# A change to a kernel

A Trainium2 kernel in raw Bass. Each change is traced through the code before it is run; then its result is given, and at the end why.

## The inputs

From the reference program:

~~~python
D_MODEL = 2048
BATCH = 1
SEQ = 256
DEPTH = 1
LRU_WIDTH = 2560
LRU_HEADS = 20
LRU_HEAD_DIM = LRU_WIDTH // LRU_HEADS
LRU_CONV = 4
LRU_CONV_LEFT = 2
LRU_C = 8.0
CONV_WIDTH = 2048
CONV_GROUPS = 16
SHORT_CONV = 3
SHORT_CONV_LEFT = 1
D_FF = 4 * D_MODEL
ALPHA = float((2 * DEPTH) ** 0.25)
BETA = float((8 * DEPTH) ** -0.25)
LN_EPS = 1e-5
SPLIT_SIZES = (LRU_WIDTH, CONV_WIDTH, CONV_WIDTH, CONV_WIDTH, D_MODEL, D_MODEL)
SPLIT_POINTS = tuple(int(v) for v in np.cumsum(SPLIT_SIZES)[:-1])
IN_COLS = int(sum(SPLIT_SIZES))
_first_inputs = first_inputs
_narrow_inputs = first_inputs
HEAD_DIM = 64
A_HEADS = 8
A_WIDTH = A_HEADS * HEAD_DIM
DILATED_PAIRS = ((128, 1), (512, 4), (2048, 16))
B_WIDTH = 512
CONV_WIDTH_2 = 31
C_Q_HEADS = 16
C_KV_HEADS = 2
C_WIDTH = C_Q_HEADS * HEAD_DIM
C_WINDOW = 128
MIX_WIDTH = A_WIDTH + B_WIDTH + C_WIDTH
IN_WIDTH = sum(IN_WIDTHS)
D_FF_2 = -(-(8 * D_MODEL) // (3 * 256)) * 256
BLOCK = 128
EPS = 1e-6
def setup_inputs(seed=0):
    out = dict(first_inputs(seed))
    for name, value in second_inputs(seed + 1).items():
        if name != "x":
            out[name + "_2"] = value
    return out
def setup_inputs(seed=0):
    import zlib
    import numpy as np
    out = dict(_drawn_inputs(seed))
    spreads = {}
    factors = {'mlp_b2': 8.0,
     'norm1_g_2': 8.0,
     'w_in_2': 8.0,
     'a_q_g_2': 8.0,
     'a_k_g_2': 8.0,
     'conv_w_2': 8.0,
     'conv_b_2': 200.0,
     'conv_ln_g_2': 200.0,
     'conv_ln_b_2': 200.0,
     'c_q_g_2': 8.0,
     'c_k_g_2': 8.0,
     'c_sinks_2': 21.434,
     'w_out_2': 8.0,
     'norm2_g_2': 8.0,
     'w_gate_2': 8.0,
     'w_up_2': 8.0,
     'w_down_2': 8.0}
    for name, (base, spread) in spreads.items():
        noise = np.random.default_rng([zlib.crc32(name.encode()), seed]).standard_normal(out[name].shape)
        drawn = base * np.exp(spread * noise) if base else spread * noise
        out[name] = __import__('jax').numpy.asarray(drawn.astype(out[name].dtype))
    for name, factor in factors.items():
        out[name] = (out[name] * factor).astype(out[name].dtype)
    return out
~~~

## The kernel

This version passes the check below. Parts that the changes do not touch are left out, as marked.

~~~python
from contextlib import ExitStack
import numpy as np
import concourse.bass as bass
from concourse import mybir
P = 128
S = 256
D = 2048
LRU_W, LRU_HEADS = 2560, 20
CONV_W = 2048
D_FF = 4 * D
D_FF2 = 5632
A_HEADS, C_HEADS, C_KV, HD = 8, 16, 2, 64
# ... lines 13 to 17 left out
SN = 4
# ... lines 19 to 43 left out
class Steps:
    def __init__(self, eng, sem):
        self.eng, self.sem, self.base, self.n = eng, sem, 0, 0
# ... lines 47 to 50 left out
    def need(self, n=None):
        self.eng.wait_ge(self.sem, self.base + (self.n if n is None else n))
    def enter(self, i, per):
        self.before, self.per = self.base + self.n, per
# ... lines 55 to 60 left out
def ds(a, n):
    return slice(a, a + n) if isinstance(a, int) else bass.ds(a, n)
def build(nc, x_in, prm_in, const_in, w8, w10, out):
    with ExitStack() as ctx:
        def sb(name, shape, dt=F32, where=ctx):
            return where.enter_context(nc.sbuf_tensor(name, shape, dt))
        def sem(name):
            return ctx.enter_context(nc.semaphore(name))
# ... lines 69 to 75 left out
        def in_turn(name, size, *phases):
            made = [region(*tensors) for tensors in phases]
            sb(name, [P, size])
            return made
        (series, _, b3), (hh,), (mx, x_res), (res, bconv, probs, probs_t, vt), (_, squares2) = in_turn(
            "region_h", HT * 2 * S,
            [("series", [P, 3, 2 * HT], F32), ("low_h", [P, 16 * 2 * S - 6 * HT], F32),
             ("b3", [P, SN, S], F32)],
            [("hh", [P, HT, 2 * S], F32R)],
            [("mx", [P, KT, 2 * S], F32R), ("x_res", [P, 2, SN, S], F32)],
            [("res", [P, KT, S], F32),
             ("bconv", [P, 4, S], F32),
             ("probs", [P, 3, 2, 3 * P], F32),
             ("probs_t", [P, 2, 2, 3 * P], F32),
             ("vt", [P, 2, 5, P], F32)],
            [("res_kept", [P, KT, S], F32), ("squares2", [P, KT, S], F32)])
        (v32,), (m32,), (squares,), (mixc,), (ff,) = in_turn(
            "region_g", KT * S,
            [("v32", [P, KT, S], F32)],
            [("m32", [P, KT, S], F32)],
# ... lines 96 to 102 stand in the diff
             ("tt", [P, 2, SN, S], F32)],
            [("vv", [P, KT, 2 * S], F32R)],
# ... lines 105 to 111 stand in the diff
            [("uf", [P, SN, S], F32), ("uu", [P, SN, 2 * S], F32R)],
            [("hid", [P, 2, SN, S], F32), ("gap", [P, 3 * S], F32),
             ("rms", [P, S], F32)],
            [("bpad", [P, 4, S + 32], F32)],
            [("bsq", [P, 4, S], F32), ("bmean", [P, S], F32), ("bsdev", [P, S], F32), ("bpart", [P, 2, S], F32)])
        by_halves = hid[:, :, :, :].rearrange("p a (t j) s -> p a t (j s)", t=2)
        half = sb("half", [P, SN, S])
        prm = sb("prm", [P, NPARAM])
        const = sb("const", [P, NCONST])
        ident, masks = const[:, 0:P], const[:, P:P + 768].rearrange("p (m n) -> p m n", m=2)
        pair_ones = const[:, 896:898]
        ones = sb("ones", [P, P])
        eps = sb("eps", [P, 3])
# ... lines 125 to 127 left out
        akt = bug[:, 4:8, :]
# ... lines 129 to 142 left out
        rsum = sb("rsum", [P, 3, 2, 2])
        sink = sb("sink", [P, 3, 2, 2])
        GA = ctx.enter_context(nc.psum_tensor("ps_a", [P, SN, 512], F32))
# ... lines 146 to 172 left out
        norm_var, norm_sd, norm_scale, norm_tok0, norm_tok1, norm_turned, norm_kept, norm_kept1 = (
            [sem(f"{k}{n}") for n in range(2)]
            for k in ("ln_var", "ln_sd", "ln_scale", "ln_tok0_", "ln_tok1_", "ln_turned", "ln_kept",
                      "ln_kept1_"))
        first_hi, first_lo = sem("first_hi"), sem("first_lo")
        first_kept, first_kept1 = sem("first_kept"), sem("first_kept1")
        ff_made, ff_hi, ff_lo, res_seed = sem("ff_made"), sem("ff_hi"), sem("ff_lo"), sem("res_seed")
        nsq, nvar, nsd = ([sem(f"{k}{n}") for n in range(4)] for k in ("norm_sq", "norm_var", "norm_sd"))
        bg_made, bg_sig, b_made = sem("bg_made"), sem("bg_sig"), sem("b_made")
        b_sum, b_mean, b_cent, b_sq, b_var, b_sd, b_norm, b_silu = (
            sem(n) for n in ("b_sum", "b_mean", "b_cent", "b_sq", "b_var", "b_sd", "b_norm", "b_silu"))
        tok_sum, tok_root, tok_ready = sem("tok_sum"), sem("tok_root"), sem("tok_ready")
        head_sq, head_var, head_sd, head_norm, head_turned, head_kept, v_kept = (
# ... lines 186 to 193 stand in the diff
        rms_ready = sem("rms_ready")
        gate_sum, gate_act = sem("gate_sum"), sem("gate_act")
        tile_done, tile_out = sem("tile_done"), sem("tile_out")
        out_done = sem("out_done")
        XX_H1, XX_N1, XX_N2 = range(3)
        Q0 = 142
        HEADS_END = (4, 12, 20, 28, 36)
        V_END, MIX_AT = 44, 44
        PAIRS = [(cqt[:, t, :], ckt[:, 0, :], 4, 1) for t in range(8)] + [(aqt[:, t, :], akt[:, t, :], t, 0) for t in range(4)]
        PAIRS_AT, EVERY = 16, 3
        B_MEAN_AT, B_VAR_AT = 45, 48
        MIX_PIECES = ([(0, p) for p in range(4, 8)] + [(1, p) for p in range(4, 8)]
                      + [(s, p) for p in (0, 2, 3, 1) for s in range(2)])
# ... lines 207 to 215 left out
        def mixed(n):
            return mix_tile(n + 8 if n < 8 else n - 8)
        def pair_at(m, late):
            n, rest = divmod(m - PAIRS_AT - late, EVERY)
            return n if rest == 0 and 0 <= n < len(PAIRS) else None
        block = ctx.enter_context(nc.Block())
        @block.sync
        def _(sp):
# ... lines 224 to 228 left out
            for b in range(8):
                if b >= 4:
                    sp.wait_ge(lo_even if b % 2 == 0 else lo_odd, 1 + (b - 4) // 2)
                sp.dma_start(zz[:, 2 * b:2 * b + 2, :], x_in[:, 2 * b:2 * b + 2, :]).then_inc(x_loaded[b], 16)
# ... lines 233 to 283 left out
        def _(pe):
# ... lines 285 to 293 left out
            def strip(q, e, group, src, kt, need, per=8, gates_of=None, gates_in=None, nout=SN, free=None,
                      free_bank=None, r0=0, ks=None, at=0, turns=True):
                tiles = [(k, j) for k in ks or range(kt) for j in range(nout)]
                main = per if gates_of is None else per - 2
                if free is not None:
                    free()
                for p, first in enumerate(range(0, len(tiles), main)):
                    r = (p + r0) % 4
                    piece = q + (p + r0) // 4
                    in_turn = list(enumerate(tiles[first:first + main]))
                    def high(order, needed, end):
                        hi_ready(piece, r)
                        for o, (k, j) in order:
                            if j == 0:
                                needed(k)
                            if k == 0 and free_bank is not None:
# ... lines 310 to 313 left out
                    def low(needed, end):
                        lo_ready(piece, r)
                        for o, (k, j) in in_turn:
# ... lines 317 to 321 left out
                    if p % 2 == 0 or not turns:
                        high(sorted(in_turn, key=lambda o: o[1][1]) if free_bank is not None and p == 0 else in_turn,
                             need, False)
                        last = low(nothing, True)
                    else:
                        low(need, False)
                        last = high(in_turn, nothing, True)
                    if gates_of is not None:
                        last = gate_pair(gates_of, e, gates_in, p, r)
                    last.then_inc(pe_piece, 1)
            def gate_pair(s, e, group, g, r):
# ... lines 333 to 338 left out
                for kind in range(2):
                    cols = slice((8 + kind) * P, (9 + kind) * P)
                    dst, hd = group[:, g % 4, kind * S:kind * S + S], g // 2
                    nc.tensor.matmul(dst, w_hi[:, r, cols], uu[:, hd, 0:S], start=True, stop=False)
                    nc.tensor.matmul(dst, w_hi[:, r, cols], uu[:, hd, S:2 * S], start=False, stop=False)
                    last = nc.tensor.matmul(dst, w_lo[:, r, cols], uu[:, hd, 0:S], start=False, stop=True)
# ... lines 345 to 359 left out
            for _ in range(11):
                nc.tensor.matmul(GA[:, 0, :], zero[:, 0:1].to_broadcast([P, P]), zero[:, 0:1].to_broadcast([P, 2 * S]),
# ... lines 362 to 376 left out
            def token_pieces(pieces, banks, src, kt, need, apart=None, begun=False):
                for q, r, _ in pieces:
                    piece_ready(q, r)
                in_turn = [(run, t, r, run is runs[-1]) for _, r, runs in pieces for run in runs for t in range(2)]
                if apart is not None:
                    in_turn.sort(key=lambda o: o[1])
                for o, ((k, to, at, n), t, r, ends) in enumerate(in_turn):
# ... lines 384 to 387 left out
                    dst = banks[:, t, to:to + n]
                    nc.tensor.matmul(dst, x_hi, hi, start=k == 0 and not begun, stop=False)
                    nc.tensor.matmul(dst, x_hi, lo, start=False, stop=False)
                    last = nc.tensor.matmul(dst, x_lo, hi, start=False, stop=k == kt - 1)
                    if t == 1 and ends:
                        last.then_inc(pe_piece, 1)
                    elif apart is not None and o == len(in_turn) // 2 - 1:
                        last.then_inc(apart, 1)
            def by_token(q, banks, src, kt, need, per=8, nout=SN, beside=None, apart=None, begun=False):
# ... lines 397 to 406 left out
                single = len(pieces) if apart is None else len(pieces) - 2
                for p in range(single):
                    if beside is not None:
                        beside(4 * (q - Q0) + p)
                    token_pieces(pieces[p:p + 1], banks, src, kt, need, begun=begun)
                if apart is not None:
                    token_pieces(pieces[single:], banks, src, kt, need, apart)
            def keep_busy(passes, bank):
                for _ in range(passes):
                    nc.tensor.matmul(bank, zero[:, 0:1].to_broadcast([P, P]), zero[:, 0:1].to_broadcast([P, 2 * S]),
                                     start=True, stop=True)
            def turn_merged(i):
                pe.wait_ge(merged, i + 1)
                for j in range(SN):
                    for t in range(2):
                        last = nc.tensor.transpose(GB[:, j // 2, (j % 2) * S + t * P:(j % 2) * S + t * P + P],
                                                   by_halves[:, 1, t, j * P:j * P + P], ident)
                last.then_inc(m_turned, 1)
            def merge_strips(i):
# ... lines 426 to 431 left out
                by_token(q + 4, GB[:, 2:4, :], vv, KT, need_v)
# ... lines 433 to 448 left out
            def residual(s):
                pe.wait_ge(x_back[s], 16)
                for t in range(2):
                    for j in range(SN):
                        last = nc.tensor.matmul(WO_BANKS[s][:, t, j * P:j * P + P], x_res[:, s % 2, j, t * P:t * P + P], ident,
# ... lines 454 to 465 left out
            def turn_normed(n, b):
# ... lines 467 to 473 left out
                for t, made in enumerate((norm_tok0[n], norm_tok1[n])):
                    pe.wait_ge(made, b + 1)
                    for j in range(SN):
                        last = nc.tensor.transpose(normed_tile(b, j)[:, t * P:t * P + P], zt[:, t, b, j * P:j * P + P], ident)
# ... lines 478 to 503 left out
            def turn_seed(b):
# ... lines 505 to 507 left out
                for j in range(SN):
                    for t in range(2):
                        last = nc.tensor.transpose(W2_BANKS[2 + b % 2][:, t, j * P:j * P + P],
                                                   res[:, SN * b + j, t * P:t * P + P], ident)
# ... lines 512 to 546 left out
            def rms_beside(n, at, need, ready, src, bank):
                def need_and_sum(k):
                    need(k)
                    if k == at:
# ... lines 551 to 553 left out
                        if n == 2:
                            for blk in range(2):
                                last = nc.tensor.matmul(GB[:, 1, 2 * blk:2 * blk + 2], src[:, 0, blk * P:blk * P + P],
# ... lines 557 to 563 left out
            pe.wait_ge(const_in_sem, 16)
            def turn_heads(x):
                pe.wait_ge(head_norm, x + 1)
                for j in range(SN if x else 1):
                    for t in range(2):
                        bank = 2 * (x % 2 == 0) + j // 2
                        last = nc.tensor.transpose(GB[:, bank, (j % 2) * S + t * P:(j % 2) * S + t * P + P],
                                                   hnb[:, t, j * P:j * P + P], ident)
                last.then_inc(head_turned, 1)
            def scores(n):
                qt, kt_, _, _ = PAIRS[n]
                if n in (0, 4, 8):
                    pe.wait_ge(head_kept, {0: 2, 4: 3, 8: 5}[n])
                if n == 0:
# ... lines 578 to 585 stand in the diff
                    pe.wait_ge(b_sd, 1)
                for hd in range(2):
                    part = slice(64 * hd, 64 * hd + 64)
                    nc.tensor.matmul(GA[:, hd, 0:P], qt[part, 0:P], kt_[part, 0:P], start=True, stop=True)
# ... lines 590 to 596 stand in the diff
                    pe.wait_ge(mix_lo, n - 1)
                for hd in range(2):
                    for c in range(3):
                        cols = slice(c * P, c * P + P)
                        last = nc.tensor.transpose(GA[:, 2 + hd, cols], probs[:, n % 3, hd, cols], ident)
# ... lines 602 to 639 stand in the diff
                if m == B_MEAN_AT:
                    pe.wait_ge(score_out, 10)
                    pe.wait_ge(b_part, 1)
                    column_sum(bpart[:, 0, :], b_sum, GA[:, 1, 0:S])
                if m == B_VAR_AT:
                    pe.wait_ge(score_out, 11)
                    pe.wait_ge(b_part, 2)
                    column_sum(bpart[:, 0, :], b_var, GA[:, 1, 0:S])
            pe.wait_ge(strip_out, outs(E_IN2 + 1))
            by_token(Q0, GB[:, 2:4, :], xx, KT, nothing, nout=2, beside=beside)
            pe.wait_ge(nsd[2], 1)
            pe.wait_ge(tok_root, 1)
            by_token(Q0 + 1, GB[:, 0:2, :], xx, KT, nothing, beside=beside)
# ... lines 653 to 661 left out
            def need_mix(k):
# ... lines 663 to 665 left out
                else:
                    n = k - 8 if k >= 8 else k + 8
                    pe.wait_ge(mix_hi, n + 1)
                    pe.wait_ge(mix_lo, n + 1)
            def narrow_piece(m, banks, p):
                q, r = Q0 + m // 4, m % 4
                tiles = [(2 * p + o // SN, o % SN, slice(o * P, o * P + P)) for o in range(8)]
                hi_ready(q, r)
                if p == 4:
                    for j in range(0, SN, 2):
                        nc.tensor.matmul(banks[:, j // 2, :], w_hi[:, r, 0:P], zero[:, 0:1].to_broadcast([P, 2 * S]),
                                         start=True, stop=False)
                for half_at in (0, S):
                    for k, j, cols in tiles:
                        if half_at == 0 and j == 0:
                            need_mix(k)
                        nc.tensor.matmul(banks[:, j // 2, (j % 2) * S:(j % 2) * S + S], w_hi[:, r, cols],
                                         mix_tile(k)[:, half_at:half_at + S], start=False, stop=False)
                lo_ready(q, r)
                for k, j, cols in tiles:
                    last = nc.tensor.matmul(banks[:, j // 2, (j % 2) * S:(j % 2) * S + S], w_lo[:, r, cols],
# ... lines 687 to 693 left out
            strip(157, E_MIX + 2, GA, mix_tile, KT, nothing, free=lambda: pe.wait_ge(mix_lo, 12))
# ... lines 695 to 703 left out
            strip(161, E_FF2, GA, x2, KT, rms_beside(3, 14, need_n2, lambda: pe.wait_ge(strip_out, outs(E_FF2)),
                                                   squares2, GB[:, 1, 0:S]), free=out_before(E_FF2))
            strip(163, E_FF2 + 1, GB, x2, KT, nothing, free=lambda: pe.wait_ge(nsd[3], 1))
            with pe.Fori(0, 9) as i:
                q, e = 6 * i + 165, 6 * i + E_FF2 + 2
                strip(q, e, GA, x2, KT, nothing, free=out_before(e))
                down(q + 2, e + 1, i, 1)
                strip(q + 4, e + 5, GB, x2, KT, nothing, free=out_before(e + 5))
            strip(219, E_FF2 + 56, GA, x2, KT, nothing, free=out_before(E_FF2 + 56))
            strip(221, E_FF2 + 57, GB, x2, KT, nothing, free=out_before(E_FF2 + 57))
# ... lines 714 to 716 left out
            for r in (2, 3):
                hi_ready(226, r)
                lo_ready(226, r)
                for j in range(SN):
                    for k in (2 * r - 4, 2 * r - 3):
                        cols = slice((k % 2 * SN + j) * P, (k % 2 * SN + j) * P + P)
                        x_hi, x_lo = ff[:, 4 + k, 0:S], ff[:, 4 + k, S:2 * S]
                        nc.tensor.matmul(GB[:, j, 0:S], w_hi[:, r, cols], x_hi, start=k == 0, stop=False)
                        nc.tensor.matmul(GB[:, j, 0:S], w_hi[:, r, cols], x_lo, start=False, stop=False)
                        last = nc.tensor.matmul(GB[:, j, 0:S], w_lo[:, r, cols], x_hi, start=False, stop=k == 3)
# ... lines 727 to 729 left out
        def _(act):
# ... lines 731 to 743 left out
            def hi_of(dst, src, made, n, done):
                act.wait_ge(made, n)
                act.activation(dst, src, ACT.Copy).then_inc(done, 1)
            for b in range(8):
                act.wait_ge(x_loaded[b], 16)
                act.activation(xx[:, 2 * b:2 * b + 2, 0:S], zz[:, 2 * b:2 * b + 2, :], ACT.Copy).then_inc(x_high, 1)
# ... lines 750 to 755 left out
            hi_of(uu[:, :, 0:S], uf[:, :, :], u_made, 1, u_hi)
# ... lines 757 to 759 left out
            def of_r(dst, s, function, way):
                for hd in range(SN):
                    c = way * HT + hd - 4 + 4 * s
                    last = act.activation(dst[:, way, hd, :], gates[:, hd, way, 0, :], function,
                                          scale=decay[:, ds(c, 1)])
                return last
            def three(s, q, e, odd, conv, wide):
                main, other = (GA, GB) if odd else (GB, GA)
                for g in range(8):
# ... lines 769 to 773 left out
                    hd, way = g // 2, g % 2
                    for kind, name in enumerate(("b_a", "b_x")):
                        last = act.activation(gates[:, hd, way, kind, :], other[:, g % 4, kind * S:kind * S + S],
                                              ACT.Sigmoid, bias=prm[:, ds(COL[name] + way * HT + hd - 4 + 4 * s, 1)])
# ... lines 778 to 781 left out
                of_r(aa, s, ACT.Exp, 0)
                split(q + 3, 1)
                of_r(aa, s, ACT.Exp, 1).then_inc(a_ready, 1)
                split(q + 3, 2)
                of_r(tt, s, ACT.Tanh, 0)
                split(q + 3, 3)
                of_r(tt, s, ACT.Tanh, 1).then_inc(tanh_ready, 1)
# ... lines 789 to 791 left out
                for way in range(2):
                    last = act.activation(gates[:, :, way, 0, :], aa[:, way, :, :], ACT.Square)
                last.then_inc(sq_ready, 1)
                split(q + 4, 1)
                if conv:
                    hi_of(uu[:, :, 0:S], uf[:, :, :], u_made, s + 1, u_hi)
# ... lines 798 to 801 left out
                act.activation(tt[:, :, :, :], tt[:, :, :, :], ACT.Sqrt, scale=-1.0).then_inc(root_ready, 1)
                splits(q + 5, N8, (1, 2, 3))
                splits(q + 6, wide, (0, 1, 2))
                hi_of(hh[:, ds(4 * s - 4, 4), 0:S], gates[:, :, 0, 0, :], h_sum, s, h_hi)
# ... lines 806 to 811 left out
            def v_hi(b):
                if b == 0:
                    act.wait_ge(h_lo, 6)
                hi_of(vv[:, 4 * b:4 * b + 4, 0:S], v32[:, 4 * b:4 * b + 4, :], vg_made, min(b + 1, 3), vg_hi)
# ... lines 816 to 862 left out
            def keep_sums(s):
                act.wait_ge(pe_piece, 4 * (68 + 2 * s))
                act.activation(zt[:, :, s, :], WO_BANKS[s], ACT.Copy).then_inc(z_kept, 1)
# ... lines 866 to 877 left out
            def normalise(n, b):
# ... lines 879 to 882 left out
                act.activation(zt[:, 0, b, :], zt[:, 0, b, :], ACT.Identity, scale=rstd[:, 0:1], bias=shift0[:, 0:1]
# ... lines 884 to 931 left out
            def gained_hi(dst, b, gain):
                for j in range(SN):
                    last = act.activation(dst[:, ds(4 * b + j, 1), 0:S], res[:, ds(4 * b + j, 1), :], ACT.Copy,
                                          scale=prm[:, ds(COL[gain] + j + 4 * b, 1)])
                last.then_inc(xx_hi, 1)
            def res_square(n, b):
                act.activation((squares if n == 2 else squares2)[:, ds(4 * b, 4), :], res[:, ds(4 * b, 4), :], ACT.Square).then_inc(nsq[n], 1)
# ... lines 939 to 941 left out
            for t in range(2):
# ... lines 943 to 945 left out
                act.activation(zt[:, t, 3, :], GA[:, 2 + t, :], ACT.Copy).then_inc(z_kept, 1)
# ... lines 947 to 949 left out
            def keep_seed(b):
                act.wait_ge(seed_turned, b + 1)
                act.activation(zt[:, :, b, :], W2_BANKS[2 + b % 2], ACT.Copy).then_inc(seed_kept, 1)
            def mlp(i, first=False, last=False):
                q, e = 8 * i + 74, 2 * i + E_MLP
                for k in range(2):
# ... lines 956 to 959 left out
                    hi_of(ff[:, 4 * k:4 * k + 4, 0:S], hid[:, k, :, :], ff_made, 2 * i + k + 1, ff_hi)
# ... lines 961 to 1001 left out
            def exps(n):
                act.wait_ge(peak_ready, n + 1)
                b = n % 3
                for hd in range(2):
                    for blk, cols in ((0, slice(0, P)), (1, slice(P, 3 * P))):
                        last = act.activation(probs[:, b, hd, cols], probs[:, b, hd, cols], ACT.Exp,
                                              bias=negm[:, b, blk, hd:hd + 1], accum_out=rsum[:, b, blk, hd:hd + 1])
                if PAIRS[n][3]:
                    for hd in range(2):
                        c = COL["sinks"] + n + 8 * hd
                        last = act.activation(sink[:, b, :, hd], negm[:, b, :, hd], ACT.Exp, bias=prm[:, c:c + 1])
                last.then_inc(exp_done, 1)
            def turned_probs(n):
                act.wait_ge(pt_psum, n + 1)
                if n >= 2:
                    act.wait_ge(o_psum, n - 1)
                act.activation(probs_t[:, n % 2, :, :], GA[:, 2:4, 0:3 * P], ACT.Copy).then_inc(pt_out, 1)
            def head_squares(x):
                act.wait_ge(pe_piece, 4 * Q0 + HEADS_END[x])
                act.activation(hsq[:, :, 0:P] if x == 0 else hsq[:, :, :], heads_of(x), ACT.Square).then_inc(head_sq, 1)
# ... lines 1022 to 1025 left out
            def keep_heads(x):
                act.wait_ge(head_turned, x + 1)
                if x == 0:
                    act.activation(ckt[:, 0, :], GB[:, 2, 0:S], ACT.Copy, scale=gqk[:, 1:2]).then_inc(head_kept, 1)
                else:
                    dst = (cqt[:, 0:4, :], cqt[:, 4:8, :], aqt[:, :, :], akt)[x - 1]
                    src = heads_of(x).rearrange("p b (j s) -> p (b j) s", j=2)
                    act.activation(dst, src, ACT.Copy, scale=gqk[:, 0:1] if x == 4 else 1.0).then_inc(head_kept, 1)
            def keep_values(end, tiles, banks):
                act.wait_ge(pe_piece, 4 * Q0 + end)
                act.wait_ge(tok_ready, 1)
                for blk in range(2):
                    last = act.activation(vt[:, blk, tiles, :].rearrange("p n c -> p (n c)"), banks[:, blk, :], ACT.Copy,
                                          scale=tok_r[:, blk, 0:1])
                last.then_inc(v_kept, 1)
            def beside(m):
                if m == V_END:
# ... lines 1043 to 1049 stand in the diff
                if m in HEADS_END:
                    if m == HEADS_END[0]:
                        keep_values(m, slice(4, 5), GB[:, 2:4, P:2 * P])
                    head_squares(HEADS_END.index(m))
                if m - 3 in HEADS_END:
                    keep_heads(HEADS_END.index(m - 3))
                n = pair_at(m, 1)
                if n is not None:
                    exps(n)
                if m - 1 in HEADS_END:
                    head_roots(HEADS_END.index(m - 1))
                if m == 2:
                    act.wait_ge(bg_made, 1)
                    act.activation(bug[:, 4:8, :], bug[:, 4:8, :], ACT.Sigmoid).then_inc(bg_sig, 1)
# ... lines 1064 to 1072 stand in the diff
                                   ).then_inc(b_sd, 1)
                if m == B_VAR_AT + 3:
                    act.wait_ge(b_norm, 1)
                    act.activation(bconv[:, :, :], bconv[:, :, :], ACT.Silu).then_inc(b_silu, 1)
                    hi_of(xx[:, 4:8, 0:S], bconv[:, :, :], b_silu, 1, b_hi)
            def next_inputs(b):
                act.wait_ge(strip_out, outs(E_MIX + b + 1))
# ... lines 1080 to 1085 stand in the diff
            next_inputs(0)
            splits(158, N8, (0, 1))
            next_inputs(1)
            splits(158, N8, (2, 3))
            splits(159, N8, (0, 1, 2))
            halves(E_MIX + 2, 4 * 159, GA)
            split(159, 3)
            split(160, 0)
            next_inputs(2)
            splits(160, N8, (1, 2, 3))
            splits(161, N8, (0, 1, 2))
            halves(E_MIX + 3, 4 * 161, GB)
            split(161, 3)
            next_inputs(3)
# ... lines 1100 to 1102 left out
            def ff_hi_of(n, at=0):
                hi_of(ff[:, at:at + 4, 0:S], hid[:, 1, :, :], ff_made, 17 + n, ff_hi)
# ... lines 1105 to 1141 left out
        def _(dve):
# ... lines 1143 to 1153 left out
            def total(e, group, dst, nout=SN):
                dve.wait_ge(half_out, e + 1 - len(narrow))
                dve.tensor_tensor(dst, group[:, 0:nout, 0:S], half[:, 0:nout, :], ALU.add).then_inc(strip_out, 1)
                dve.wait_ge(strip_out, outs(e + 1))
            def add_total(e, group, dst):
                dve.wait_ge(half_out, e + 1 - len(narrow))
                own.done(dve.tensor_tensor(dst, group[:, :, 0:S], dst, ALU.add))
                own.need()
                dve.tensor_tensor(dst, half[:, :, :], dst, ALU.add).then_inc(strip_out, 1)
            def lo_of(dst, src, hi, n, hi_sem, done):
                dve.wait_ge(hi_sem, n)
                dve.tensor_tensor(dst, src, hi.bitcast(F32), ALU.subtract).then_inc(done, 1)
# ... lines 1166 to 1173 left out
            for b in range(8):
                lo_of(xx[:, 2 * b:2 * b + 2, S:2 * S], zz[:, 2 * b:2 * b + 2, :], xx[:, 2 * b:2 * b + 2, 0:S],
# ... lines 1176 to 1205 left out
            own.done(dve.scalar_tensor_tensor(gqk[:, 0:1], column("aq_g", 0), HD ** 0.5, column("ak_g", 0), ALU.mult, ALU.mult))
            own.done(dve.scalar_tensor_tensor(gqk[:, 1:2], column("cq_g", 0), HD ** 0.5, column("ck_g", 0), ALU.mult, ALU.mult))
# ... lines 1208 to 1210 left out
            def conv_u(s, k):
                for hd in range(SN):
                    y, x, w = uf[:, hd, :], padded[:, hd, k:k + S], column("lru_w", k * HT + hd + 4 * s)
                    if k == 0:
                        ins = dve.tensor_scalar(y, x, w, column("lru_b", hd + 4 * s), ALU.mult, ALU.add)
                    else:
                        own.need(u_taps[hd])
                        ins = dve.scalar_tensor_tensor(y, x, w, y, ALU.mult, ALU.add)
                    if k == 3 and hd == SN - 1:
                        ins.then_inc(u_made, 1)
                    else:
                        u_taps[hd] = own.done(ins)
# ... lines 1223 to 1234 left out
            def times(e, group, dst, vg=True, between=None):
                dve.wait_ge(half_out, e + 1)
                dve.tensor_tensor(half[:, :, :], group[:, :, 0:S], half[:, :, :], ALU.add).then_inc(strip_out, 1)
                if between is not None:
                    between()
                dve.wait_ge(strip_out, outs(e + 1))
                product = dve.tensor_tensor(dst, dst, half[:, :, :], ALU.mult)
# ... lines 1242 to 1256 left out
            def three(s, q, e, odd, last_heads):
# ... lines 1258 to 1262 left out
                def times_u(heads):
                    for way in range(2):
                        own.done(dve.tensor_tensor(gates[:, heads, way, 1, :], gates[:, heads, way, 1, :],
                                                   uf[:, heads, :], ALU.mult))
                def scans(way, order):
                    for hd in range(SN):
                        own.done(dve.tensor_tensor_scan(gates[:, hd, way, 0, order], aa[:, way, hd, order],
                                                        tt[:, way, hd, order], 0.0, ALU.mult, ALU.add))
                def one_less(way):
                    return dve.scalar_tensor_tensor(tt[:, way, :, :], gates[:, :, way, 0, :], 1.0, tt[:, way, :, :],
# ... lines 1273 to 1276 left out
                times_u(slice(0, 2))
# ... lines 1278 to 1287 left out
                times_u(slice(2, 4))
# ... lines 1289 to 1316 left out
                for way in range(2):
                    own.done(dve.tensor_tensor(tt[:, way, :, :], tt[:, way, :, :], gates[:, :, way, 1, :], ALU.mult))
                low(22)
                own.need()
                scans(0, slice(None))
                low(23)
                scans(1, slice(None, None, -1))
                low(24)
                own.need()
                dve.tensor_tensor(gates[:, :, 0, 0, :], gates[:, :, 0, 0, :], gates[:, :, 1, 0, :],
# ... lines 1327 to 1329 left out
                def hh_low():
                    lo_of(hh[:, heads_now, S:2 * S], gates[:, :, 0, 0, :], hh[:, heads_now, 0:S], s, h_hi, h_lo)
# ... lines 1332 to 1348 left out
            def v_lo(b):
                lo_of(vv[:, 4 * b:4 * b + 4, S:2 * S], v32[:, 4 * b:4 * b + 4, :], vv[:, 4 * b:4 * b + 4, 0:S],
# ... lines 1351 to 1393 left out
            def each_token(t):
                return t[:, :].unsqueeze(1).to_broadcast([P, SN, S])
            def strip_stats(b, t, src):
                own.done(dve.bn_stats(stats[:, t, b, :], src))
            def all_stats(n, t):
                own.need()
                dve.bn_aggr(mean_var[:, t, :], stats[:, t, :, :].rearrange("p a b -> p (a b)")).then_inc(norm_var[n], 1)
            def normalise(n, b):
                dve.tensor_scalar(zt[:, 1, b, :], zt[:, 1, b, :], mean_var[:, 1, 0:1], rstd[:, 1:2],
# ... lines 1403 to 1461 left out
            for b in range(3):
                los(2 * b + 69)
                dve.wait_ge(z_kept, b + 1)
                for t in range(2):
                    strip_stats(b, t, zt[:, t, b, :])
# ... lines 1467 to 1475 left out
            def add_tokens(i, q, n, t, count):
# ... lines 1477 to 1484 left out
                blocks = slice(0, 2) if t is None else t
                dve.tensor_tensor(zt[:, blocks, n, :], W2_BANKS[n][:, blocks, :], zt[:, blocks, n, :], ALU.add
                                  ).then_inc(acc_out, 1)
            def mlp(i, first=False, last=False):
# ... lines 1489 to 1504 left out
                def summed(n):
                    if last:
                        dve.wait_ge(acc_out, 36 + n)
                        for t in range(2):
                            strip_stats(n, t, zt[:, t, n, :])
# ... lines 1510 to 1524 left out
                if last:
                    dve.wait_ge(acc_out, 39)
                    strip_stats(3, 0, zt[:, 0, 3, :])
# ... lines 1528 to 1530 left out
                if last:
                    dve.wait_ge(acc_out, 40)
                    strip_stats(3, 1, zt[:, 1, 3, :])
# ... lines 1534 to 1541 left out
            def gained_lo(dst, b, base, gain):
                dve.wait_ge(xx_hi, base + b + 1)
                for j in range(SN):
                    t = ds(4 * b + j, 1)
                    last = dve.scalar_tensor_tensor(dst[:, t, S:2 * S], res[:, t, :], column(gain, j + 4 * b),
                                                    dst[:, t, 0:S].bitcast(F32), ALU.mult, ALU.subtract)
# ... lines 1548 to 1554 left out
            total(E_IN2, GB, bug[:, 0:4, :])
# ... lines 1556 to 1562 left out
            own.done(dve.scalar_tensor_tensor(eps_d[:, :, :], tok_sd[:, :, :], HD * RMS_EPS, tok_sd[:, :, :],
# ... lines 1564 to 1567 left out
            own.done(by_rms(bug[:, 0:4, :]))
            los(142, N8, (1, 2))
            total(E_IN2 + 1, GA, bug[:, 4:8, :])
            by_rms(bug[:, 4:8, :]).then_inc(bg_made, 1)
            tap_of = [None] * 4
            def taps(first, last):
                for n in range(first, last):
                    k, tile = divmod(n, 4)
                    y, x = bconv[:, tile, :], bpad[:, tile, k:k + S]
# ... lines 1577 to 1587 left out
            def prepare(n):
                kind, b = PAIRS[n][3], n % 3
                dve.wait_ge(score_psum, n + 1)
                if n >= 3:
                    dve.wait_ge(pt_psum, n - 2)
                dve.tensor_tensor(probs[:, b, :, :], GA[:, 0:2, 0:3 * P],
                                  masks[:, kind, :].unsqueeze(1).to_broadcast([P, 2, 3 * P]), ALU.add).then_inc(score_out, 1)
                dve.wait_ge(score_out, n + 1)
                own.done(dve.reduce_max(peak[:, b, 0, :], probs[:, b, :, 0:P], AX.X))
                own.done(dve.reduce_max(peak[:, b, 1, :], probs[:, b, :, P:3 * P], AX.X))
                own.need()
                if kind == 0:
                    last = dve.tensor_scalar(negm[:, b, :, :], peak[:, b, :, :], -1.0, None, ALU.mult)
                else:
                    for hd in range(2):
# ... lines 1603 to 1609 stand in the diff
                    own.done(dve.tensor_tensor(rsum[:, b, :, :], rsum[:, b, :, :], sink[:, b, :, :], ALU.add))
# ... lines 1611 to 1623 stand in the diff
                own.done(dve.tensor_reduce(hsum[:, :, 0:n], hsq[:, :, 0:64 * n].rearrange("p b (h d) -> p b h d", d=HD),
                                           AX.X, ALU.add))
                own.need()
                dve.tensor_tensor(hsum[:, :, 0:n], hsum[:, :, 0:n], eps_d[:, :, 0:1].to_broadcast([P, 2, n]),
                                  ALU.add).then_inc(head_var, 1)
            def norm_heads(x):
                n = 8 if x else 2
                dve.wait_ge(head_sd, x + 1)
                own.done(dve.reciprocal(hrn[:, :, 0:n], hsd[:, :, 0:n]))
                own.need()
                if x:
                    dve.wait_ge(head_turned, x)
                dve.tensor_tensor(hnb[:, :, 0:64 * n].rearrange("p b (h d) -> p b h d", d=HD),
                                  heads_of(x).rearrange("p b (h d) -> p b h d", d=HD),
                                  hrn[:, :, 0:n].unsqueeze(3).to_broadcast([P, 2, n, HD]), ALU.mult).then_inc(head_norm, 1)
            def part_of(tiles):
                own.done(dve.tensor_tensor(bpart[:, :, :], tiles[:, 0:2, :], tiles[:, 2:4, :], ALU.add))
                own.need()
                dve.tensor_tensor(bpart[:, 0, :], bpart[:, 0, :], bpart[:, 1, :], ALU.add).then_inc(b_part, 1)
            def beside(m):
# ... lines 1644 to 1652 stand in the diff
                    norm_heads(HEADS_END.index(m - 1))
                if m == 2:
                    dve.wait_ge(bg_sig, 1)
                    own.need()
                    own.done(dve.tensor_tensor(bpad[:, :, 30:30 + S], bug[:, 0:4, :], bug[:, 4:8, :], ALU.mult))
                    own.need()
                taps(taps_by(m - 1), taps_by(m))
# ... lines 1660 to 1668 stand in the diff
                if m == B_VAR_AT + 1:
                    dve.wait_ge(b_sd, 1)
                    own.done(dve.reciprocal(bmean[:, :], bsdev[:, :]))
                    own.need()
                    own.done(dve.tensor_tensor(bconv[:, :, :], bconv[:, :, :], each_token(bmean), ALU.mult))
                if m == B_VAR_AT + 2:
                    own.need()
                    for j in range(4):
                        last = dve.tensor_scalar(bconv[:, j, :], bconv[:, j, :], column("cln_g", j), column("cln_b", j),
                                                 ALU.mult, ALU.add)
                    last.then_inc(b_norm, 1)
                if m == B_VAR_AT + 4:
                    lo_of(xx[:, 4:8, S:2 * S], bconv[:, :, :], xx[:, 4:8, 0:S], 1, b_hi, b_lo)
            def mixed_in(b, banks):
                tiles = res[:, 4 * b:4 * b + 4, :]
                dve.wait_ge(pe_piece, 4 * Q0 + MIX_END - 1 + b)
                dve.tensor_tensor(tiles, banks.rearrange("p b (j s) -> p (b j) s", j=2), tiles, ALU.add).then_inc(strip_out, 1)
                dve.wait_ge(strip_out, outs(E_MIX + b + 1))
# ... lines 1687 to 1695 stand in the diff
            lo(157, 3)
            mixed_in(1, GB[:, 0:2, :])
            los(158)
            los(159, N8, (0, 1, 2))
            add_total(E_MIX + 2, GA, res[:, 8:12, :])
            lo(159, 3)
            lo(160, 0)
            gained_lo(x2, 2, 4 * XX_N2, "n2_g")
            los(160, N8, (1, 2, 3))
            los(161, N8, (0, 1, 2))
            add_total(E_MIX + 3, GB, res[:, 12:16, :])
            lo(161, 3)
            gained_lo(x2, 3, 4 * XX_N2, "n2_g")
            def strip_before(q, e, group, dst):
                los(q + 1)
                los(q + 2, N8, (0, 1, 2))
                total(e, group, dst)
# ... lines 1713 to 1782 left out
def strips(w, width=SN * P, per=2):
    rows, cols = w.shape
    a = w.reshape(rows // (per * P), per, P, cols // width, width)
    return a.transpose(3, 0, 2, 1, 4).reshape(-1, P, per * width)
def tiles_of(w):
    rows, cols = w.shape
    return w.reshape(rows // P, P, cols // P, P).transpose(0, 2, 1, 3).reshape(-1, P, P)
# ... lines 1790 to 1794 left out
def lay_out(a):
# ... lines 1796 to 1801 left out
    for s in range(1, 6):
        main = tiles_of(strip(w_lru, s) if s < 5 else strip(w_b, 0)).reshape(8, 8, P, P)
        heads = slice(4 * (s - 1), 4 * s)
# ... lines 1805 to 1814 left out
    for i in range(8):
        rows = slice(8 * P * i, 8 * P * (i + 1))
# ... lines 1817 to 1821 left out
    cq = cq.reshape(D, 2, 8, HD).transpose(0, 2, 1, 3).reshape(D, C_HEADS * HD)
# ... lines 1823 to 1825 left out
    woc = wo[D // 2:].reshape(2, 8, HD, D).transpose(1, 0, 2, 3).reshape(D // 2, D)
# ... lines 1827 to 1845 left out
def constants():
# ... lines 1847 to 1853 left out
    halves = (np.arange(P)[:, None] // HD == np.arange(2)[None, :]).astype(float)
# ... lines 1855 to 1867 left out
~~~

## The check

Each version is built for the chip and then run in the instruction-level simulator with its race detector on. The run must end, and the outputs must be finite and agree with the reference within bounds. A version can fail by a data race, a semaphore race, a deadlock, NaN or inf, wrong values, a read of memory that it has not written, or a refusal by the build. The simulator fills memory that was never written with NaN and refuses most reads of bytes that still belong to an earlier tile.

## Change 1, to the kernel above

~~~diff
--- before.py
+++ after.py
@@ -96,7 +96,7 @@
             [("squares", [P, KT, S], F32)],
             [("mixc", [P, C_HEADS // 2, 2 * S], F32R)],
             [("ff", [P, 8, 2 * S], F32R)])
-        (gates, aa, tt), (vv,), (zz,), (zt, stats), (bug, hsq, hnb, cqt, ckt, aqt, on), (x2,) = in_turn(
+        (gates, aa, tt), (vv,), (zz,), (zt, stats), (bug, hsq, hnb, cqt, ckt, aqt), (x2,) = in_turn(
             "region_v", KT * 2 * S,
             [("gates", [P, SN, 2, 2, S], F32),
              ("aa", [P, 2, SN, S], F32),
@@ -105,7 +105,7 @@
             [("zz", [P, KT, S], F32)],
             [("zt", [P, 2, SN, 512], F32), ("stats", [P, 2, SN, 6], F32)],
             [("bug", [P, 8, S], F32), ("hsq", [P, 2, 512], F32), ("hnb", [P, 2, 512], F32),
-             ("cqt", [P, 8, S], F32), ("ckt", [P, 1, S], F32), ("aqt", [P, 4, S], F32), ("on", [P, 2, P], F32)],
+             ("cqt", [P, 8, S], F32), ("ckt", [P, 1, S], F32), ("aqt", [P, 4, S], F32)],
             [("x2", [P, KT, 2 * S], F32R)])
         (uf, uu), (hid, _, rms), (bpad,), (bsq, bmean, bsdev, bpart) = in_turn(
             "region_u", 3 * SN * S,
@@ -186,8 +186,7 @@
             sem(n) for n in ("head_sq", "head_var", "head_sd", "head_norm", "head_turned", "head_kept", "v_kept"))
         score_psum, score_out, peak_ready, exp_done = (
             sem(n) for n in ("score_psum", "score_out", "peak_ready", "exp_done"))
-        pt_psum, pt_out, o_psum, o_scaled, o_turned = (
-            sem(n) for n in ("pt_psum", "pt_out", "o_psum", "o_scaled", "o_turned"))
+        p_scaled, pt_psum, pt_out, o_psum = (sem(n) for n in ("p_scaled", "pt_psum", "pt_out", "o_psum"))
         mix_hi, mix_lo = sem("mix_hi"), sem("mix_lo")
         sq_summed, b_part = sem("sq_summed"), sem("b_part")
         b_hi, b_lo = sem("b_hi"), sem("b_lo")
@@ -578,8 +577,6 @@
                     pe.wait_ge(strip_out, outs(E_IN2 + 2))
                 if n >= 1:
                     pe.wait_ge(score_out, n)
-                if n >= 2:
-                    pe.wait_ge(o_scaled, n - 1)
                 if PAIRS_AT + EVERY * n > B_MEAN_AT:
                     pe.wait_ge(b_mean, 1)
                 if PAIRS_AT + EVERY * n > B_VAR_AT:
@@ -590,7 +587,7 @@
                     last = nc.tensor.matmul(GA[:, hd, P:3 * P], qt[part, P:S], kt_[part, 0:S], start=True, stop=True)
                 last.then_inc(score_psum, 1)
             def transposes(n):
-                pe.wait_ge(exp_done, n + 1)
+                pe.wait_ge(p_scaled, n + 1)
                 if n >= 1:
                     pe.wait_ge(pt_out, n)
                 if n >= 2:
@@ -602,38 +599,26 @@
                 last.then_inc(pt_psum, 1)
             def values(n):
                 v = PAIRS[n][2]
-                pe.wait_ge(pt_out, n + 1)
-                pe.wait_ge(score_out, min(n + 2, 12))
-                if n >= 1:
-                    pe.wait_ge(o_scaled, n)
+                pe.wait_ge(pt_out, min(n + 2, 12))
                 if n in (0, 8):
                     pe.wait_ge(v_kept, 1 + (n == 8))
                 for hd in range(2):
                     part = slice(64 * hd, 64 * hd + 64)
-                    p_t = probs_t[:, n % 2, hd, :]
-                    nc.tensor.matmul(GA[:, 0, 64 * hd:64 * hd + 64], p_t[:, 0:P], vt[:, 0, v, part], start=True, stop=True)
-                    dst = GA[:, 0, P + 64 * hd:P + 64 * hd + 64]
-                    nc.tensor.matmul(dst, p_t[:, P:2 * P], vt[:, 0, v, part], start=True, stop=False)
-                    last = nc.tensor.matmul(dst, p_t[:, 2 * P:3 * P], vt[:, 1, v, part], start=False, stop=True)
+                    nc.tensor.matmul(GA[part, 2, 0:S], vt[:, 0, v, part], probs_t[:, n % 2, hd, 0:S], start=True, stop=False)
+                for hd in range(2):
+                    part = slice(64 * hd, 64 * hd + 64)
+                    last = nc.tensor.matmul(GA[part, 2, P:S], vt[:, 1, v, part], probs_t[:, n % 2, hd, S:S + P],
+                                            start=False, stop=True)
                 last.then_inc(o_psum, 1)
-            def turn_out(n):
-                pe.wait_ge(o_scaled, n + 1)
-                pe.wait_ge(pt_out, min(n + 2, 12))
-                for blk in range(2):
-                    last = nc.tensor.transpose(GA[:, 2, blk * P:blk * P + P], on[:, blk, :], ident)
-                last.then_inc(o_turned, 1)
             def beside(m):
                 if m - 3 in HEADS_END:
                     turn_heads(HEADS_END.index(m - 3))
                 n = pair_at(m, 3)
                 if n is not None:
                     transposes(n)
-                n = pair_at(m, 5)
+                n = pair_at(m, 7)
                 if n is not None:
                     values(n)
-                n = pair_at(m, 7)
-                if n is not None:
-                    turn_out(n)
                 n = pair_at(m, 0)
                 if n is not None:
                     scores(n)
@@ -1043,7 +1028,7 @@
                     keep_values(V_END, slice(0, 4), GB[:, 0:2, :])
                 n = pair_at(m, 7)
                 if n is not None:
-                    hi_of(mixed(n)[:, 0:S], GA[:, 2, 0:S], o_turned, n + 1, mix_hi)
+                    hi_of(mixed(n)[:, 0:S], GA[:, 2, 0:S], o_psum, n + 1, mix_hi)
                 n = pair_at(m, 3)
                 if n is not None:
                     turned_probs(n)
@@ -1064,9 +1049,6 @@
                 if m == B_MEAN_AT:
                     act.wait_ge(b_sum, 1)
                     act.activation(bmean[:, :], GA[:, 1, 0:S], ACT.Copy, scale=1.0 / (4 * P)).then_inc(b_mean, 1)
-                if m == B_MEAN_AT + 2:
-                    act.wait_ge(b_cent, 1)
-                    act.activation(bsq[:, :, :], bconv[:, :, :], ACT.Square).then_inc(b_sq, 1)
                 if m == B_VAR_AT:
                     act.wait_ge(b_var, 1)
                     act.activation(bsdev[:, :], GA[:, 1, 0:S], ACT.Sqrt, scale=1.0 / (4 * P), bias=eps[:, 1:2]
@@ -1080,6 +1062,9 @@
                 gained_hi(x2, b, "n2_g")
                 res_square(3, b)
             for m in range(MIX_END):
+                if m == B_MEAN_AT + 2:
+                    act.wait_ge(b_cent, 1)
+                    act.activation(bsq[:, :, :], bconv[:, :, :], ACT.Square).then_inc(b_sq, 1)
                 split(Q0 + (m + 3) // 4, (m + 3) % 4)
                 beside(m)
             split(157, 3)
@@ -1603,7 +1588,7 @@
                         last = dve.tensor_scalar(negm[:, b, :, hd], peak[:, b, :, hd], column("sinks", n + 8 * hd),
                                                  -1.0, ALU.max, ALU.mult)
                 last.then_inc(peak_ready, 1)
-            def scale_out(n):
+            def scale_probs(n):
                 b = n % 3
                 dve.wait_ge(exp_done, n + 1)
                 if PAIRS[n][3]:
@@ -1611,13 +1596,11 @@
                     own.need()
                 own.done(dve.reciprocal(rsum[:, b, :, :], rsum[:, b, :, :]))
                 own.need()
-                dve.wait_ge(o_psum, n + 1)
-                if n >= 1:
-                    dve.wait_ge(o_turned, n)
-                dve.tensor_tensor(on[:, :, :].rearrange("p b (h d) -> p (b h) d", h=2),
-                                  GA[:, 0, 0:S].rearrange("p (g d) -> p g d", d=HD),
-                                  rsum[:, b, :, :].rearrange("p b h -> p (b h)").unsqueeze(2).to_broadcast([P, 4, HD]),
-                                  ALU.mult).then_inc(o_scaled, 1)
+                for blk, cols in ((0, slice(0, P)), (1, slice(P, 3 * P))):
+                    part = probs[:, b, :, cols]
+                    last = dve.tensor_tensor(part, part, rsum[:, b, blk, :].unsqueeze(2).to_broadcast(
+                        [P, 2, cols.stop - cols.start]), ALU.mult)
+                last.then_inc(p_scaled, 1)
             def head_variance(x):
                 n = 8 if x else 2
                 dve.wait_ge(head_sq, x + 1)
@@ -1644,9 +1627,6 @@
                 n = pair_at(m, 7)
                 if n is not None:
                     lo_of(mixed(n)[:, S:2 * S], GA[:, 2, 0:S], mixed(n)[:, 0:S], n + 1, mix_hi, mix_lo)
-                n = pair_at(m, 0)
-                if n is not None:
-                    prepare(n)
                 if m in HEADS_END:
                     head_variance(HEADS_END.index(m))
                 if m - 1 in HEADS_END:
@@ -1660,9 +1640,6 @@
                 if m == B_MEAN_AT - 1:
                     dve.wait_ge(b_made, 4)
                     part_of(bconv)
-                if m == B_VAR_AT - 1:
-                    dve.wait_ge(b_sq, 1)
-                    part_of(bsq)
                 if m == B_MEAN_AT + 1:
                     dve.wait_ge(b_mean, 1)
                     dve.tensor_tensor(bconv[:, :, :], bconv[:, :, :], each_token(bmean), ALU.subtract).then_inc(b_cent, 1)
@@ -1687,9 +1664,15 @@
                 gained_lo(x2, b, 4 * XX_N2, "n2_g")
                 narrow.append(E_MIX + b)
             for m in range(MIX_END):
-                n = pair_at(m, 5)
+                n = pair_at(m, 2)
                 if n is not None:
-                    scale_out(n)
+                    scale_probs(n)
+                n = pair_at(m, 0)
+                if n is not None:
+                    prepare(n)
+                if m == B_VAR_AT - 1:
+                    dve.wait_ge(b_sq, 1)
+                    part_of(bsq)
                 lo(Q0 + (m + 3) // 4, (m + 3) % 4)
                 beside(m)
             mixed_in(0, GB[:, 2:4, :])
~~~

### Trace

1. The diff, hunk by hunk.
 - region_v: `on` is dropped, so the phase shrinks.
 - Semaphores: `o_scaled` and `o_turned` go, `p_scaled` comes.
 - PE `scores`: the `o_scaled` wait is removed.
 - PE `transposes`: waits `p_scaled` instead of `exp_done`.
 - PE `values`: writes GA bank 2 directly in [feature, token] form, and waits `pt_out` min(n+2, 12).
 - PE `turn_out` is removed, and `values` moves from late 5 to late 7.
 - ACT: the hi half waits `o_psum`. The square into `bsq` moves before the split.
 - DVE: `scale_out` becomes `scale_probs` on `probs` at late 2. `prepare` and `part_of(bsq)` move ahead of `lo`.

2. Mathematics of `values`. `probs_t[..., 0:P]` holds query block 0 on key block 0, `P:2P` holds query block 1 on key block 0, and `2P:3P` holds block 1 on block 1. With `vt[:, 0, v, part]` stationary and `probs_t[:, n % 2, hd, 0:S]` moving, the output is V0ᵀ times both query blocks. The second matmul adds `vt[:, 1, v, part]` times `S:S + P` = 256:384 on columns `P:S`. Partition 64·hd+d is the feature, which is what the removed transpose of `on` gave. Values agree.

3. Written-bits. Do the two `start=True` matmuls clear each other? The Trainium skill's PSUM page puts a clear at bank × written 32-partition quadrants. Head 0 covers quadrants 0 and 1, head 1 covers 2 and 3. Each accumulate follows its own start. Columns 0:P never get `stop=True`, but that page says `last_mm` has no effect on the chip. Output starts 0 and 64 are legal column positions, and both heads use all 128 rows. Closed.

4. `scale_probs(n)`. It waits `exp_done` n+1; after the reciprocal comes `own.need()`. `rsum[:, b, blk, :]` is [P, 2], broadcast to [P, 2, 128] or [P, 2, 256], the same shape as `part`. Both operands are SBUF tensors at partition 0. Sums are per query row, and queries are on partitions, so scaling before the transpose is right. `last.then_inc(p_scaled, 1)` precedes `pe.wait_ge(p_scaled, n + 1)`. Slot n%3 is rewritten by `prepare(n+3)` after `pt_psum` ≥ n+1. Closed.

5. Schedule, with PAIRS_AT 16 and EVERY 3: scores(n) at m=16+3n, exps at 17+3n, scale_probs at 18+3n, transposes and turned_probs at 19+3n, values and hi/lo at 23+3n. For n=0 that is 16, 17, 18, 19, 23; for n=5: 31, 32, 33, 34, 38; for n=11: 49, 50, 51, 52, 56.

6. Deadlock? DVE at m=16 waits `score_psum` 1, which PE issues in beside(16) before piece 16, and that piece was prepared at m=13. scale_probs(0) at 18 needs ACT's exps(0) at 17. values(0) at 23 wants `pt_out` 2, given by turned_probs(1) at 22, after transposes(1) at 22. turned_probs(2) at 25 wants `o_psum` 1, from values(0) at 23. values(11) wants `pt_out` 12, reached at 52. No cycle here.

7. The b branch. `b_mean` comes from ACT at 45, `b_cent` from DVE at 46, and `b_sq` from ACT at the head of 47. DVE `part_of(bsq)` is at the head of 47, column_sum at 48, `b_sd` at 48, and scores(11) at 49 waits it. All waits point back. Bank 1 no longer meets `values` at all. scores(10) at 46 waits `b_mean`. Closed.

8. Banks 0 and 1. scores(n) writes GA banks 0 and 1; their reader is prepare(n-1), covered by `pe.wait_ge(score_out, n)`. `values` no longer uses bank 0, so the dropped `o_scaled` waits lose nothing there.

9. Bank 2 has three kinds of access: transposes(n) with turned_probs(n) reading; values(n) writing; and `hi_of(mixed(n)[:, 0:S], GA[:, 2, 0:S], o_psum, ...)` on ACT with `lo_of(mixed(n)..., GA[:, 2, 0:S], ...)` on DVE reading. Is values(n) ordered after the hi/lo reads of pair n-1?
 - values(0) at 23: no previous pair. transposes(1) was read out by `pt_out` 2.
 - values(5) at 38: transposes(6) at 37 precedes it on PE and waits `mix_lo` n-1 = 5, so pairs 0..4 are fully read. Ordered.
 - values(10) at 53: transposes(11) at 52 waited `mix_lo` 10, pairs 0..9 read. Ordered.
 - values(11) at 56: there is no transposes(12). The last `mix_lo` wait seen is 10. Pair 10's reads need `mix_lo` 11.

10. Does another wait cover pair 10 before values(11)? `pt_out` 12 is from ACT beside(52), while hi(10) is in ACT beside(53), later on that queue. `p_scaled` 12 is from DVE at m=51, before lo(10) at 53. Previously `turn_out(11)` waited `o_scaled` 12, issued by DVE at m=54, after lo(10); that is the removed edge.

11. Weight pieces as a cover? Iteration m on ACT and DVE prepares piece m+3 before beside(m). PE in beside(56) has taken pieces up to 55, made at iteration 52. Even piece 56 is made in iteration 53 before beside(53), where pair 10 is read. Only piece 57 would order it.

12. `need_mix` as a cover? From MIX_AT 44 the 16 entries of MIX_PIECES occupy m=44..59. At 52 and 53, p=0 gives k=0,1, n=8,9, so `mix_lo` 10. At 54 and 55, p=2 gives k=4,5, the b tiles; their low half comes from DVE beside(52), before lo(10). p=1 (k=2,3, n=10,11) is first reached at m=58. The loop calling `narrow_piece` is left out; nothing printed supplies `mix_lo` 11 by m=56.

13. Effect. values(11) writes bank 2, all quadrants, columns 0:S, with only PE order after values(10). ACT's hi(10) and DVE's lo(10) read those same bytes with no edge to the write. It is a write-after-read race and, if they coincide, the bank × quadrant collision of the PSUM page. Slower timing would also corrupt pair 10, but the missing edge exists on every schedule.

14. Other removals: `on` had no reader but `turn_out`. turned_probs(n) overwriting slot n%2 waits `o_psum` n-1, so values(n-2) is done. Clean.

15. Weighing: arithmetic, shapes, written-bits and liveness close. One fault stays open, the last pair's write to GA bank 2 against the reads of pair 10, left by the removed `o_scaled` wait. The forecast is a data race reported there; the remaining doubt is the unprinted mix loop and its waits.

Verdict before the run: it fails with a data race (chance of passing: 17 in 100).

### Result

The version failed with a data race.

~~~text
PsumBankConflict: PSUM bank conflict (core 0): PE WRITE(ps_a) and the earlier Activation READ(ps_a) both use PSUM bank 2, partitions 0-31, and nothing orders them: the earlier instruction is Activation instruction #1064 and engine PE is only synchronized with Activation instructions through #1062.
Prior Instruction I-12138 : ACT Activation wait:S[o_psum]>=11 out=[dt.float32r@xx_set+1024:[[8192, 128], [1, 256]]] in=[dt.float32@ps_a_set+1024:[[2048, 128], [1, 256]], 0, 1, 0] func=ActivationFunctionType.Copy  update:S[mix_hi]++1
Current Instruction I-7801 :  PE Matmult wait:S[pt_out]>=12 out=[dt.float32@ps_a_set+1024:[[2048, 64], [1, 256]]] in=[dt.float32@probs_t_set+768:[[1536, 128], [1, 256]], dt.float32@vt_set+384:[[1280, 128], [1, 64]]] start_tensor_calc=True stop_tensor_calc=False tile_size=(128, 64) tile_position=(0, 0) 
~~~

## Trying a fix

Steps 9 to 13 found this. PE's `I-7801`, waiting `pt_out` >= 12, is `values(11)`; Activation `I-12138`, waiting `o_psum` >= 11, is pair 10's high half. A repair can supply `mix_lo` 11 before that write; `values` is where the removed wait stood.

~~~diff
--- before.py
+++ after.py
@@ -601,4 +601,6 @@
                 v = PAIRS[n][2]
                 pe.wait_ge(pt_out, min(n + 2, 12))
+                if n == 11:
+                    pe.wait_ge(mix_lo, n)
                 if n in (0, 8):
                     pe.wait_ge(v_kept, 1 + (n == 8))
~~~

`mix_lo` 11 follows DVE's read of pair 10, which itself waits `mix_hi` 11, so both reads of bank 2 precede the write. The increment comes from DVE's iteration 53, which needs `values(10)` of PE's iteration 53, not iteration 56, so no cycle appears. Earlier pairs are held by `transposes(n+1)`, and no space changes. The remaining doubt is a hidden second fault, such as columns 0:P read without a closing `stop=True`. Chance of passing: 85 in 100.

The patched version passed the check.

The run confirms that one added wait on `mix_lo` 11 clears the conflict and adds no deadlock; the patched version was not run on a chip. It cures the fault, giving up an overlap of `values(11)` with pair 10's reads. The columns 0:P raised no error. The text before the patch says "`values` is where the removed wait stood". Its removed wait was `o_scaled` 11, from DVE at m=51, before lo(10) at 53; the protecting one, `o_scaled` 12, stood in `turn_out`.

## Why change 1 failed

The deciding rule comes from the message and the PSUM page: accesses of two engines to one bank and quadrant must be ordered. Before the change `values` used bank 0, and the last bank 2 writer, `turn_out(11)`, waited `o_scaled` 12, which followed DVE's low half of pair 10. By that page an overlap on a chip raises PSUM_COLLISION and spoils the reads; whether these two overlap in time there was not run.

The trace in hindsight. The forecast was right. Steps 9 and 10 decided it: the last `mix_lo` wait before `values(11)` is 10, and `pt_out` 12 precedes hi(10) on ACT.

Step 7 has false words: "Bank 1 no longer meets `values` at all". The removed `values` lines name only `GA[:, 0, ...]`, so it never wrote bank 1.

Step 12 assigns pieces to m=44..59 and treats k=4,5 as b tiles through left-out lines. The message bears out its result, since the read comes after the last Activation instruction that PE is synchronized with.

The DVE read in step 13 is not named by the message; the same missing edge covers it, and the wait added in the patched version orders it. The doubt about unprinted waits is settled.

To carry over. When an output moves to another PSUM bank and a stage with its semaphore is removed, check for every pair, the last one included, which wait orders its write after the previous pair's reads. An order borrowed from the next pair's step is missing at the last pair.
